# A change to a kernel

A Trainium2 kernel in raw Bass. Each change is traced through the code before it is run; then its result is given, and at the end why.

## The inputs

From the reference program:

~~~python
D_MODEL = 1024
BATCH = 1
SEQ = 256
DEPTH = 1
DEC_BATCH = 8
DEC_SEQ = 1
PAST_LEN = 256
PAGE_SIZE = 128
H_A = 4
DK_A = 128
DV_A = 128
W_A = H_A * DV_A
HGRN_CHUNK = 64
H_B = 4
DK_B = 64
DV_B = 2 * DK_B
QK_B = H_B * 2 * DK_B
W_B = H_B * DV_B
Q_BLOCK = 128
NEG_INF = -1e30
N_EXPERTS = 32
TOP_K = 4
D_FF = D_MODEL
SWIGLU_LIMIT = 7.0
SWIGLU_ALPHA = 1.702
MOE_BLOCK = 128
EPS = 1e-6
IN_SPLITS = (W_A, 2 * W_A, 3 * W_A, 4 * W_A, 4 * W_A + QK_B, 4 * W_A + 2 * QK_B,
             4 * W_A + 2 * QK_B + W_B, 4 * W_A + 2 * QK_B + W_B + D_MODEL)
D_IN = 4 * W_A + 2 * QK_B + W_B + 2 * D_MODEL
kernel_name = 'hgrn2_diffattn_moe_decoder_step'
~~~

The reference program's inputs, by name, type and shape:

~~~text
x_prompt: float32 [1, 256, 1024]
x_sample: float32 [8, 1, 1024]
cache_k: float32 [1, 20, 128, 4, 128]
cache_v: float32 [1, 20, 128, 4, 128]
state_hgrn: float32 [1, 8, 4, 128, 128]
page_table: int32 [8, 2]
c_prompt: float32 [1, 1024]
c_sample: float32 [8, 1024]
w_mod: float32 [1, 1024, 6144]
b_mod: float32 [1, 6144]
g_pre_mix: float32 [1, 1024]
g_post_mix: float32 [1, 1024]
g_pre_ffn: float32 [1, 1024]
g_post_ffn: float32 [1, 1024]
w_in: float32 [1, 1024, 5632]
hgrn_lb: float32 [2, 512]
g_hgrn: float32 [1, 4, 128]
lam_q1: float32 [1, 64]
lam_k1: float32 [1, 64]
lam_q2: float32 [1, 64]
lam_k2: float32 [1, 64]
g_subln: float32 [1, 128]
w_proj_a: float32 [1, 512, 1024]
w_proj_b: float32 [1, 512, 1024]
w_out: float32 [1, 1024, 1024]
w_router: float32 [1, 1024, 32]
b_router: float32 [1, 32]
w_gate_up: float32 [1, 32, 1024, 2048]
b_gate_up: float32 [1, 32, 2048]
w_down: float32 [1, 32, 1024, 1024]
b_down: float32 [1, 32, 1024]
~~~

## The kernel

This version passes the check below. Parts that the changes do not touch are left out, as marked.

~~~python
from contextlib import ExitStack
import numpy as np
import concourse.bass as bass
from concourse import mybir
F32 = mybir.dt.float32
BF16 = mybir.dt.bfloat16
I32 = mybir.dt.int32
U32 = mybir.dt.uint32
ALU = mybir.AluOpType
ACT = mybir.ActivationFunctionType
AX = mybir.AxisListType.X
P = 128
D = 1024
KC = D // P
TP = 256
NS = 8
T = TP + NS
NCH = 3
H = 4
DV = 128
W = H * DV
CHUNK = 64
NHC = TP // CHUNK
PAGE = 128
NPG = 2
PAST = NPG * PAGE
E = 32
TOPK = 4
M = 64
MAXB = E + T * TOPK // M
LIMIT = 7.0
ALPHA = 1.702
EPS = 1e-6
LAM_INIT = 0.2
NEG = -1e30
SLOT = 2048
D_IN = 5632
CONST_WIDTHS = [("ident", 128), ("ones", 128), ("tri", 128), ("iota_slot", M), ("iota_e", E),
                ("causal", 128), ("bias", H * 384), ("scan", T), ("sbias", PAST + 1), ("pair", 32),
                ("selp", 128), ("sels", NS), ("maps", 2), ("lamc", 2), ("onehot_e", E)]
CONST = {}
# ... lines 42 to 45 left out
NCONST = _at
def constants():
    c = np.zeros((P, NCONST), np.float32)
    def put(name, a):
        at, w = CONST[name]
        c[: a.shape[0], at:at + w] = a
# ... lines 52 to 55 left out
    put("iota_slot", np.tile(np.arange(M), (P, 1)))
    put("iota_e", np.tile(np.arange(E), (P, 1)))
    put("causal", ((p[:, None] // CHUNK == p[None, :] // CHUNK) & (p[:, None] <= p[None, :])))
    slopes = 2.0 ** (-8.0 * np.arange(1, H + 1) / H)
    bias = np.zeros((P, H, 384))
    for h in range(H):
        for lo, q0, n in ((0, 0, 128), (128, 128, 256)):
# ... lines 63 to 65 left out
    put("scan", np.tile((np.arange(T) % CHUNK != 0) & (np.arange(T) < TP), (P, 1)))
# ... lines 67 to 75 left out
IN_ORDER = [4, 5, 6, 0, 1, 2, 3, 7, 8, 9, 10]
IN_NAMES = {0: [f"aq{j}" for j in range(4)], 1: [f"af{j}" for j in range(4)], 2: ["va0", "va1", "vas"],
# ... lines 78 to 81 left out
UNITS = [("mod", 0, k) for k in range(KC)]
_mods = [("mod", g, k) for g in (1, 2) for k in range(KC)]
for _u in IN_ORDER:
    for _half in range(2):
        UNITS.append(("in", _u, _half))
        UNITS += _mods[:2]
        _mods = _mods[2:]
UNITS += [("pb", 0), ("pb", 1), ("pa", 0), ("pa", 1)] + [("wo", q) for q in range(4)]
UNIT_AT = {u: n for n, u in enumerate(UNITS)}
AUX_ORDER = ["vt", "mt0"] + [f"xt{k}" for k in range(KC)] + """
    qs tok0 tok1 toks qb0 qb1 qb2 qb3 vbs sc00 sc01 sc10 sc11 sc20 sc21 sc30 sc31
    pt0 pt1 qb4 pt2 qb5 pt3 qb6 ob0 qb7 ob1 ss ob2 ob3 kt0 kt1 pd as0 as1
    kv0 vas kv1 kks kv2 ou00 ou01 kv3 mt1 ou10 ou11 oa0 oa1 oa2 oa3 ou20 ou21 ou30 ou31 mt2
    nb0 nb1 nb2 na0 na1 na2 g1p0 g1p1 g1s0 g1s1""".split()
AUX_ORDER += ([f"h2t{k}" for k in range(KC)] + [f"h2r{c}{i}" for c in range(NCH) for i in range(2)]
              + ["rt0", "rt1", "rt2", "pos", "g2p0", "g2p1", "g2s0", "g2s1"])
AUX = {n: i for i, n in enumerate(AUX_ORDER)}
PROJ_ORDER = [n for u in IN_ORDER for n in IN_NAMES[u]]
PROJ = {n: i for i, n in enumerate(PROJ_ORDER)}
NPROJ = len(PROJ_ORDER)
def build(nc, a, o):
    ctx = ExitStack()
    with ctx:
        def sb(name, shape, dt=F32):
            return ctx.enter_context(nc.sbuf_tensor(name, shape, dt))
        sems = {}
        def S(name):
            if name not in sems:
                sems[name] = ctx.enter_context(nc.semaphore(name))
            return sems[name]
# ... lines 112 to 119 left out
        G = sb("G", [P, 2, D])
        va = sb("va", [P, 2, W])
        vas = sb("vas", [NS, W])
# ... lines 123 to 125 left out
        agT = sb("agT", [P, H, T])
# ... lines 127 to 139 left out
        ybuf = nc.dram_tensor("ybuf", (MAXB * M, D), F32, kind="Internal").ap()
        PB = [ctx.enter_context(nc.psum_tensor(f"PB{i}", [P, 512], F32)) for i in range(8)]
        def C(name, rows=P):
            at, w = CONST[name]
            return cst[0:rows, at:at + w]
        ident = C("ident")
        def late_tile(i, n=H * T):
            return late[:, i * H * T:i * H * T + n]
        AQ, FG, LN, GC, KK, KD, ET, OA, OB = (
            late_tile(i).rearrange("p (h t) -> p h t", h=H) for i in range(9))
        base = 9 * H * T
        SA = late[:, base:base + NHC * W].rearrange("p (c h v) -> p c h v", c=NHC, h=H)
        S0 = late[:, base + 2048:base + 4096].rearrange("p (s b v) -> p s b v", s=2, b=NS)
        QT = late[:, base + 4096:base + 4096 + H * T].rearrange("p (h t) -> p h t", h=H)
        at = base + 4096 + H * T
        KT_ = late[:, at:at + H * T].rearrange("p (h t) -> p h t", h=H)
        ET_rows = late_tile(6, 2 * W).rearrange("p (c n) -> p c n", c=2)
        A_rows = wide[:, 0:2 * W].rearrange("p (c h t) -> p c h t", c=2, h=H)
        def pr(h):
            return gates[:, h * 384:(h + 1) * 384]
# ... lines 160 to 163 left out
        eps = sb("eps", [P, 1])
        VTs = sb("VTs", [P, 72])
        AQf, FGf, LNf, GCf, KKf, KDf, ETf, OAf, OBf = (late_tile(i) for i in range(9))
# ... lines 167 to 171 left out
        vpg = G[:, :, :].rearrange("p s (g n) -> p s g n", g=NPG)
# ... lines 173 to 180 left out
        VT = sb("VT", [P, P])
        VC, VG1, VG2, VLB, VGA, VGB, NV = 0, 72, 80, 88, 96, 100, 101
# ... lines 183 to 203 left out
        assert at <= 640, at
        def sv(n, lo=0, hi=None, rows=P, r0=0):
            s, w = sm[n]
            return small[r0:rows, s + lo:s + (w if hi is None else hi)]
# ... lines 208 to 219 left out
        def slot(i):
            return ring[:, i * SLOT:(i + 1) * SLOT] if i < 4 else late[:, (i - 4) * SLOT:(i - 3) * SLOT]
        def aux(name):
            return PB[5 + AUX[name] % 3]
        rows_of = [P, P, NS]
        def after_unit(n):
            u = UNITS[n]
            if u[0] == "mod":
                return "mod_used", KC * u[1] + u[2] + 1
            if u[0] == "in":
                names = IN_NAMES[u[1]]
                if u[2] == 1:
                    return "proj_full", PROJ[names[-1]] + 1
                return ("proj_full", PROJ[names[1]] + 1) if len(names) == 4 else ("tok_half", 1 if u[1] == 6 else 2)
            if u[0] in ("pb", "pa"):
                return "merge_full", (KC if u[0] == "pa" else 0) + 4 * (u[1] + 1)
            return "yo_full", NCH
# ... lines 237 to 259 left out
            def load_expert(e, u):
                one = slice(e, e + 1) if isinstance(e, int) else bass.ds(e, 1)
                if u < 8:
                    src = a["w_gate_up"][0, one, u * P:(u + 1) * P, :]
                    src = src.rearrange("e p n -> p (e n)")
                    dst = slot(u)
                else:
                    src = a["w_down"][0, one, (u - 8) * 2 * P:(u - 7) * 2 * P, :]
                    src = src.rearrange("e (k p) n -> p (e k) n", p=P)
                    dst = slot(u).rearrange("p (k n) -> p k n", k=2)
                sp.dma_start(dst, src).then_inc(S(f"w{u}_landed"), 16)
# ... lines 271 to 286 left out
        def _(pool):
# ... lines 288 to 309 left out
            pool.wait_ge(S("pg_loaded"), 16)
            def pages(b, dst, cache, sem):
                for g in range(NPG):
                    page = pool.value_load(pgt[0:1, b * NPG + g:b * NPG + g + 1], min_val=0,
                                           max_val=a["cache_k"].shape[1] - 1)
                    src = a[cache][0, bass.ds(page, 1), :, :, :].rearrange("a p h n -> p (a h n)")
                    pool.dma_start(dst[:, b % 2, g, :], src).then_inc(S(f"{sem}{b % 2}_loaded"), 16)
            pool.wait_ge(S("hT_ready"), 1)
            for b in range(NS):
                if b >= 2:
                    pool.wait_ge(S("k_used"), b - 1)
                pages(b, kpg, "cache_k", "k")
            pages(0, vpg, "cache_v", "v")
            pages(1, vpg, "cache_v", "v")
            def next_values(lo):
                for b in (lo, lo + 1):
                    pool.wait_ge(S("v_used"), b - 1)
                    pages(b, vpg, "cache_v", "v")
            for h in range(H):
                pool.wait_ge(S("s0_ready"), h + 1)
                pool.dma_start(st_out[h], S0[:, h % 2, :, :]).then_inc(S(f"s0_{h % 2}_stored"), 16)
                if h == 0:
                    pool.wait_ge(S("state_ready"), 1)
                    pool.dma_start(o[4][0, 0].rearrange("h k v -> k h v"), SA[:, NHC - 1, :, :]).then_inc(S("st_stored"), 16)
                if h + 2 < H:
                    pool.wait_ge(S(f"s0_{h % 2}_stored"), 16)
                    pool.wait_ge(S("osa_used"), h + 1)
                    pool.dma_start(S0[:, h % 2, :, :], st_in[h + 2]).then_inc(S(f"s0_{h % 2}_loaded"), 16)
                if h >= 1:
                    next_values(2 * h)
            pool.wait_ge(S("tab_ready"), 1)
            pool.wait_ge(S("cst_loaded"), 16)
            at, _w = CONST["onehot_e"]
            pool.tensor_copy(sel[:, :], cst[0:96, at:at + 1].to_broadcast([96, M])).then_inc(S("sel_ready"), 1)
            with pool.Fori(1, E) as e:
                first = pool.value_load(tab[0:1, bass.ds(e, 1)], min_val=0, max_val=MAXB)
                pool.wait_ge(S("y_done"), first)
                pool.tensor_copy(sel[:, :], cst[0:96, bass.ds(e + at, 1)].to_broadcast([96, M])).then_inc(S("sel_ready"), 1)
            pool.wait_ge(S("y_all_stored"), 1)
# ... lines 349 to 358 left out
        def _(pe):
            def begin(name):
                if AUX[name] >= 3:
                    pe.wait_ge(S("aux_free"), AUX[name] - 2)
                return aux(name)
            def full(mm):
                mm.then_inc(S("aux_full"), 1)
            def unit(*key):
                n = UNIT_AT[key]
                pe.wait_ge(S(f"piece{n % 4}_landed"), 16 * (n // 4 + 1))
                return slot(n % 4)
            def tr(out, in_, n=P):
                return pe.transpose(out, in_, ident[0:n, 0:n])
            pe.wait_ge(S("small_loaded"), 16 * 8)
            full(tr(begin("vt")[:, 0:NV], vrows[0:NV, :], NV))
            def mod_part(g, k):
                if k == 0:
                    if g:
                        pe.wait_ge(S("mod_free"), g)
                    else:
                        pe.wait_ge(S("cT_ready"), 1)
                w = unit("mod", g, k)
                for j in range(4):
                    mm = pe.matmul(PB[4][32 * j:32 * j + 32, :], cT[:, k, :], w[:, j * 512:(j + 1) * 512],
                                   start=(k == 0), stop=(k == KC - 1))
                mm.then_inc(S("mod_used"), 1)
            mods = [(g, k) for g in (1, 2) for k in range(KC)]
            def two_mods():
                for _ in range(min(2, len(mods))):
                    mod_part(*mods.pop(0))
            def mod_cols(name, g):
                pe.wait_ge(S("mod_free"), g + 1)
                bank = begin(name)
                for q in range(4):
                    mm = tr(bank[:, q * P:(q + 1) * P], mod[:, g, q * P:(q + 1) * P])
                full(mm)
            def proj_bank(name):
                i = PROJ[name]
                if i >= 4:
                    pe.wait_ge(S("proj_free"), i - 3)
                return PB[i % 4]
            def in_T(u, *between):
                for j, name in enumerate(IN_NAMES[u]):
                    w = unit("in", u, j // 2)
                    bank = proj_bank(name)
                    for k in range(KC):
                        mm = pe.matmul(bank[:, 0:T], w[:, k * 256 + (j % 2) * P:k * 256 + (j % 2 + 1) * P], hT[:, k, :],
                                       start=(k == 0), stop=(k == KC - 1))
                    mm.then_inc(S("proj_full"), 1)
                    if j % 2:
                        two_mods()
                    if between:
                        for step in between[j]:
                            step[0](*step[1:])
            def in_tok(u, *between):
                names = IN_NAMES[u]
                banks = [proj_bank(n) for n in names]
                for half in range(2):
# ... lines 417 to 425 left out
                    for j in range(2):
                        for k in range(KC):
                            mm = pe.matmul(banks[2][:, (2 * half + j) * NS:(2 * half + j + 1) * NS],
                                           w[:, k * 256 + j * P:k * 256 + (j + 1) * P],
                                           hT[:, k, TP:T], start=(k == 0), stop=(k == KC - 1))
                    mm.then_inc(S("proj_full" if half else "tok_half"), 1)
                    two_mods()
                    for step in between[3 * half + 2]:
                        step[0](*step[1:])
            def feature_major(prefix, ready, first):
                for k in range(KC):
                    if k == 0:
                        pe.wait_ge(S(ready), 1)
                    bank = begin(f"{prefix}{k}")
                    for c in range(NCH):
                        n = rows_of[c]
                        mm = tr(bank[:, c * P:c * P + n], first[0:n, c, k * P:(k + 1) * P], n)
                    full(mm)
            def keys_to_rows(c):
                bank = begin(f"kt{c}")
                pe.wait_ge(S("hg_k2"), 1)
                for h in range(H):
                    mm = tr(bank[:, h * P:(h + 1) * P], LN[:, h, c * P:(c + 1) * P])
                full(mm)
            def chunk_scores(c):
                bank = begin(f"as{c}")
                pe.wait_ge(S("hg_qk"), 1)
                for h in range(H):
                    mm = pe.matmul(bank[:, h * P:(h + 1) * P], KD[:, h, c * P:(c + 1) * P],
                                   AQ[:, h, c * P:(c + 1) * P], start=True, stop=True)
                full(mm)
            def chunk_update(c):
                bank = begin(f"kv{c}")
                pe.wait_ge(S("k2_rows"), 2)
                pe.wait_ge(S("proj_free"), PROJ["va1"] + 1)
                r = (c % 2) * CHUNK
                for h in range(H):
                    mm = pe.matmul(bank[:, h * P:(h + 1) * P],
                                   ET_rows[r:r + CHUNK, c // 2, h * P:(h + 1) * P],
                                   va[r:r + CHUNK, c // 2, h * P:(h + 1) * P], start=True, stop=True)
                full(mm)
            def out_a(h):
                bank = begin(f"oa{h}")
                pe.wait_ge(S("state_ready"), 1)
                for c in range(2):
                    mm = pe.matmul(bank[:, c * P:(c + 1) * P], va[:, c, h * P:(h + 1) * P],
                                   A_rows[:, c, h, :], start=True, stop=False)
                    for i in range(2):
                        g = 2 * c + i
                        if g:
                            mm = pe.matmul(bank[:, g * CHUNK:(g + 1) * CHUNK], SA[:, g - 1, h, :],
                                           AQ[:, h, g * CHUNK:(g + 1) * CHUNK], start=False, stop=(i == 1))
                full(mm)
            def rows_from(name, src, cols, n):
                bank = begin(name)
                pe.wait_ge(S("proj_free"), PROJ["bq3" if src is QT else "bk3"] + 1)
                if name == "kks":
                    pe.wait_ge(S("kk_ready"), 1)
                for h in range(H):
                    mm = tr(bank[0:n, h * P:(h + 1) * P], src[:, h, cols])
                full(mm)
            def value_rows(name, src):
                bank = begin(name)
                pe.wait_ge(S("proj_free"), PROJ[name] + 1)
                for h in range(H):
                    mm = tr(bank[0:NS, h * P:(h + 1) * P], sv(src, h * NS, (h + 1) * NS))
                full(mm)
            def outer(h):
                for b in range(2):
                    bank = begin(f"ou{h}{b}")
                    pe.wait_ge(S("aux_free"), AUX["kks"] + 1)
                    pe.wait_ge(S("vm_ready"), h + 1)
                    full(pe.matmul(bank[:, :], tok[0:NS, h * P:(h + 1) * P], vm[:, 4 * b:4 * b + 4, :],
                                   start=True, stop=True))
            def out_sample(h):
                pe.wait_ge(S("mod_free"), 3)
                pe.wait_ge(S("s0_ready"), h + 1)
                for b in range(NS):
                    mm = pe.matmul(PB[4][:, h * NS + b:h * NS + b + 1], S0[:, h % 2, b, :],
                                   AQ[:, h, TP + b:TP + b + 1], start=True, stop=True)
                mm.then_inc(S("osa_used"), 1)
            def scores(h, m):
                bank = begin(f"sc{h}{m}")
                pe.wait_ge(S("proj_free"), PROJ["bk3"] + 1)
                q, kk = QT[64 * m:64 * m + 64, h, :], KT_[64 * m:64 * m + 64, h, :]
                pe.matmul(bank[:, 0:P], q[:, 0:P], kk[:, 0:P], start=True, stop=True)
                full(pe.matmul(bank[:, P:3 * P], q[:, P:2 * P], kk[:, 0:2 * P], start=True, stop=True))
            def probs_T(h):
                bank = begin(f"pt{h}")
                pe.wait_ge(S("pd_ready"), h + 1)
                for i in range(3):
                    mm = tr(bank[:, i * P:(i + 1) * P], pr(h)[:, i * P:(i + 1) * P])
                full(mm)
            def out_b(h):
                bank = begin(f"ob{h}")
                pe.wait_ge(S("aux_free"), AUX[f"pt{h}"] + 1)
                pe.wait_ge(S("proj_free"), PROJ["vb1"] + 1)
                v = vb[:, :, h * P:(h + 1) * P]
                pe.matmul(bank[:, 0:P], v[:, 0, :], pr(h)[:, 0:P], start=True, stop=True)
                pe.matmul(bank[:, P:2 * P], v[:, 0, :], pr(h)[:, P:2 * P], start=True, stop=False)
                full(pe.matmul(bank[:, P:2 * P], v[:, 1, :], pr(h)[:, 2 * P:3 * P], start=False, stop=True))
            def query_rows(b):
                bank = begin(f"qb{b}")
                pe.wait_ge(S("aux_free"), AUX["qs"] + 1)
                full(pe.matmul(bank[:, :], ident[0:NS, b:b + 1].to_broadcast([NS, P]), qs_rows[0:NS, :],
                               start=True, stop=True))
            def sample_scores():
                bank = begin("ss")
                pe.wait_ge(S("cst_loaded"), 16)
                pe.wait_ge(S("self_ready"), 1)
                pe.wait_ge(S("k_used"), NS)
                for g in range(NPG):
                    tr(bank[0:64, g * P:(g + 1) * P], sS[:, g, :])
                full(pe.matmul(bank[0:64, PAST:PAST + 1], self_lhs, C("ones")[:, 0:1], start=True, stop=True))
            def sample_probs():
                bank = begin("pd")
                pe.wait_ge(S("pair_ready"), 1)
                for g in range(NPG):
                    pe.matmul(bank[:, g * 32:(g + 1) * 32], sP[:, g * P:(g + 1) * P], sC, start=True, stop=True)
                full(pe.matmul(bank[:, 64:96], sPb, sC, start=True, stop=True))
            def sample_values(b):
                pe.wait_ge(S("mod_free"), 3)
                pe.wait_ge(S("aux_free"), AUX["pd"] + 1)
                pe.wait_ge(S(f"v{b % 2}_loaded"), 32 * (b // 2 + 1))
                for h in range(H):
                    for g in range(NPG):
                        mm = pe.matmul(PB[4][:, 64 + h * NS + b:65 + h * NS + b], vpg[:, b % 2, g, h * P:(h + 1) * P],
                                       sD[:, g * 32 + b * H + h:g * 32 + b * H + h + 1],
                                       start=(g == 0), stop=(g == NPG - 1))
                mm.then_inc(S("v_used"), 1)
            for k in range(KC):
                mod_part(0, k)
            mod_cols("mt0", 0)
            feature_major("xt", "xn_ready", xn)
            pe.wait_ge(S("hT_ready"), 1)
            in_T(4)
            in_T(5)
            in_tok(6, [(rows_from, "qs", QT, slice(TP, T), NS)],
                   [(rows_from, "tok0", KT_, slice(0, P), P)],
                   [(rows_from, "tok1", KT_, slice(P, 2 * P), P)],
                   [(rows_from, "toks", KT_, slice(TP, T), NS), (query_rows, 0)],
                   [(query_rows, 1)], [(query_rows, 2)])
            in_T(0, [(query_rows, 3), (value_rows, "vbs", "vbT")], [(scores, 0, 0)], [(scores, 0, 1)], [(scores, 1, 0)])
            in_T(1, [(scores, 1, 1)], [(scores, 2, 0)], [(scores, 2, 1)], [(scores, 3, 0)])
            in_tok(2, [(scores, 3, 1)], [(probs_T, 0)], [(probs_T, 1)], [(query_rows, 4)], [(probs_T, 2)],
                   [(query_rows, 5)])
            in_T(3, [(probs_T, 3), (query_rows, 6)], [(out_b, 0), (query_rows, 7)], [(out_b, 1), (sample_scores,)],
                 [(out_b, 2), (out_b, 3)])
            in_T(7, [(keys_to_rows, 0), (keys_to_rows, 1)], [(sample_probs,)], [(chunk_scores, 0)], [(chunk_scores, 1)])
            in_T(8, [(chunk_update, 0), (value_rows, "vas", "vaT")],
                 [(chunk_update, 1), (rows_from, "kks", KK, slice(TP, T), NS)],
                 [(chunk_update, 2), (outer, 0)], [(chunk_update, 3), (mod_cols, "mt1", 1)])
            in_T(9, [(out_sample, 0), (outer, 1)], [(out_a, 0), (out_a, 1)],
                 [(out_sample, 1), (out_a, 2), (out_a, 3), (sample_values, 0), (sample_values, 1)],
                 [(outer, 2), (sample_values, 2), (sample_values, 3)])
            in_T(10, [(out_sample, 2), (outer, 3)], [(sample_values, 4), (sample_values, 5)],
                 [(out_sample, 3), (sample_values, 6), (sample_values, 7)], [(mod_cols, "mt2", 2)])
            for xname, sq, ready in (("b", KDf, "sqb_ready"), ("a", ETf, "sqa_ready")):
                pe.wait_ge(S(ready), 1)
                for i in range(3):
                    full(pe.matmul(begin(f"n{xname}{i}")[:, 0:352], C("ones"), sq[:, i * 352:(i + 1) * 352],
                                   start=True, stop=True))
            def branch(name, src, first):
                for s in range(KC):
                    w = unit(name, s // 4)
                    i = first + s
                    if i >= 4:
                        pe.wait_ge(S("merge_free"), i - 3)
                    for h in range(H):
                        mm = pe.matmul(PB[i % 4][:, 0:T], w[:, h * 512 + (s % 4) * P:h * 512 + (s % 4 + 1) * P],
                                       src[:, h, :], start=(h == 0), stop=(h == H - 1))
                    mm.then_inc(S("merge_full"), 1)
            pe.wait_ge(S("proj_free"), NPROJ)
            pe.wait_ge(S("oF_ready"), 1)
            branch("pb", OB, 0)
            def spread(kind, tile, j0):
                for who, sl, n in (("p", C("selp"), P), ("s", C("sels"), NS)):
                    for i in range(2):
                        j = j0 + i
                        mm = pe.matmul(begin(f"{kind}{who}{i}")[0:n, :], sl[32 * j:32 * j + 32, :],
                                       tile[32 * j:32 * j + 32, :], start=True, stop=True, tile_position=(32 * j, 0))
                        full(mm)
            pe.wait_ge(S("grow_ready"), 2)
            spread("g1", mod[:, 1, :], 0)
            pe.wait_ge(S("oF_ready"), 2)
            branch("pa", OA, KC)
            pe.wait_ge(S("merge_free"), 2 * KC)
# ... lines 613 to 650 left out
            def gather():
                for k in range(KC):
                    for c in range(NCH):
                        mm = pe.matmul(PB[3][:, k * M:(k + 1) * M], xn[:, c, k * P:(k + 1) * P],
                                       mo["Pm"][:, c * M:(c + 1) * M], start=(c == 0), stop=(c == NCH - 1))
                mm.then_inc(S("gathered"), 1)
# ... lines 657 to 701 left out
        def _(act):
            chain = {}
            def do(ins, sem="act_link"):
                chain[sem] = chain.get(sem, 0) + 1
                ins.then_inc(S(sem), 1)
                act.wait_ge(S(sem), chain[sem])
# ... lines 708 to 730 left out
            def bank(name):
                i = PROJ[name]
                act.wait_ge(S("proj_full"), i + 1)
                return PB[i % 4]
            def take(dst, name, j, func=ACT.Copy, **kw):
                do(act.activation(dst[:, j, :], bank(f"{name}{j % 8}")[:, 0:T], func, **kw), "proj_free")
            def prompt_exp(h, m):
                i = 2 * h + m
                act.wait_ge(S("s_ready"), i + 1)
                for q, (lo, hi) in enumerate(((0, P), (P, 3 * P))):
                    c = 2 * i + q
                    s = att[h % 2][:, m, lo:hi]
                    do(act.activation(s, s, ACT.Exp, bias=sv("nm", c, c + 1), accum_out=sv("l", c, c + 1)), "p_ready")
            def take_rows(name, dst, sample):
                for c in range(2):
                    do(act.activation(dst[:, c, :], bank(f"{name}{c}")[:, :], ACT.Copy), "proj_free")
                do(act.activation(sample, bank(f"{name}s")[:, 0:32], ACT.Copy), "proj_free")
# ... lines 748 to 782 left out
            act.wait_ge(S("gd_ready"), 1)
            do(act.activation(LN[:, :, 0:TP], LN[:, :, 0:TP], ACT.Exp))
            do(act.activation(sv("egl").rearrange("p (h c) -> p h c", h=H),
                              GC[:, :, CHUNK - 1:TP:CHUNK], ACT.Exp), "egl_ready")
            for j in range(H):
                take(agT, "ag", j)
            act.wait_ge(S("ss_ready"), 1)
            do(act.activation(sP, sP, ACT.Exp, bias=sv("snm", rows=64), accum_out=sv("sl", rows=64)), "sp_ready")
            do(act.activation(OAf, agT[:, :, :].rearrange("p h t -> p (h t)"), ACT.Sigmoid), "gsig_ready")
            act.wait_ge(S("aux_free"), AUX["ob3"] + 1)
            for j in range(KC):
                take(gaT, "ga", j, ACT.Sigmoid)
            for j in range(KC):
                take(gbT, "gb", j, ACT.Sigmoid)
            act.wait_ge(S("ob_ready"), 1)
            do(act.activation(KDf, OBf, ACT.Square), "sqb_ready")
            act.wait_ge(S("oa_ready"), 1)
            do(act.activation(ETf, OAf, ACT.Square), "sqa_ready")
            for i, ms in enumerate((GCf, LNf)):
                act.wait_ge(S("ms_ready"), i + 1)
                do(act.activation(ms, ms, ACT.Sqrt, bias=eps[:, :]), "hrms_ready")
            for c in range(NCH):
                n = rows_of[c]
                act.wait_ge(S("yo_full"), c + 1)
                for i in range(2):
                    do(act.activation(eqt[0:n, 0:512], PB[2 * (c % 2) + i][0:n, :], ACT.Square,
                                      accum_out=sv("y2", 2 * c + i, 2 * c + i + 1, n)), "y2_ready")
                act.wait_ge(S("y2_summed"), c + 1)
                do(act.activation(sv("rs", c, c + 1, n), sv("rs", c, c + 1, n), ACT.Sqrt, scale=1.0 / D,
                                  bias=eps[0:n, :]), "yrms_ready")
            for c in range(NCH):
                n = rows_of[c]
# ... lines 815 to 823 left out
            act.wait_ge(S("gathered"), 1)
            act.activation(mo["xT"], PB[3][:, :], ACT.Copy).then_inc(S("xT_ready"), 1)
            act.wait_ge(S("tab_ready"), 1)
            nblocks = act.value_load(tab[0:1, E:E + 1], min_val=1, max_val=MAXB)
            with act.Fori(0, nblocks) as b:
                act.wait_ge(S("glu_ready"), b + 1)
                act.activation(mo["sig"], mo["glu"], ACT.Sigmoid, scale=ALPHA).then_inc(S("sig_ready"), 1)
                act.wait_ge(S("gathered"), b + 2)
                act.activation(mo["xT"], PB[3][:, :], ACT.Copy).then_inc(S("xT_ready"), 1)
                act.wait_ge(S("actT_done"), b + 1)
                act.activation(mo["actT"], PB[4][:, :], ACT.Copy).then_inc(S("actT_ready"), 1)
                act.wait_ge(S("y_done"), b + 1)
                act.wait_ge(S("y_stored"), b * 32)
                act.activation(mo["y"], PB[2][:, :], ACT.Copy).then_inc(S("y_free"), 1)
                act.wait_ge(S("y_free"), b + 1)
                for half in range(2):
# ... lines 840 to 863 left out
        def _(dve):
            chain = {}
            def do(ins, sem="dve_link"):
                chain[sem] = chain.get(sem, 0) + 1
                ins.then_inc(S(sem), 1)
                dve.wait_ge(S(sem), chain[sem])
            def bank(name):
                dve.wait_ge(S("aux_full"), AUX[name] + 1)
                return aux(name)
            def ts(out, in_, s1, s2, op0, op1=None, sem="dve_link"):
                do(dve.tensor_scalar(out, in_, s1, s2, op0, op1) if op1 is not None
                   else dve.tensor_scalar(out, in_, s1, None, op0), sem)
            def tt(out, x0, x1, op, sem="dve_link"):
                do(dve.tensor_tensor(out, x0, x1, op), sem)
            def stt(out, x0, s, x1, op0, op1, sem="dve_link"):
                do(dve.scalar_tensor_tensor(out, x0, s, x1, op0, op1), sem)
            def copy(out, in_, sem="dve_link"):
                do(dve.tensor_copy(out, in_), sem)
            do(dve.memset(small[:, :], 0.0))
# ... lines 883 to 903 left out
            def mod_rows(g):
                dve.wait_ge(S("mod_used"), KC * (g + 1))
                if g == 0:
                    dve.wait_ge(S("bmod_loaded"), 64)
                do(dve.tensor_tensor(mod[:, g, :], PB[4][:, :], mod[:, g, :], ALU.add), "mod_free")
            def scale_cols(A, b4, kind, gains):
                src = b4.rearrange("p (q j r) -> p j q r", q=4, j=4)[:, 2 * kind:2 * kind + 2, :, 0:9]
                for j in range(2):
                    g = VT[:, gains + 4 * j:gains + 4 * j + 4].unsqueeze(2).to_broadcast([P, 4, 9])
                    stt(A[:, 4 * j:4 * j + 4, :], src[:, j], 1.0, g, ALU.add, ALU.mult)
            def shift_cols(SH, b4, kind):
                src = b4.rearrange("p (q j r) -> p j q r", q=4, j=4)[:, 2 * kind:2 * kind + 2, :, 0:9]
                for j in range(2):
                    copy(SH[:, 4 * j:4 * j + 4, :], src[:, j])
            def free():
                dve.nop().then_inc(S("aux_free"), 1)
            def modulate(prefix, A, SH):
                for k in range(KC):
                    b = bank(f"{prefix}{k}")
                    ts(hT[:, k, 0:TP], b[:, 0:TP], A[:, k, 0:1], SH[:, k, 0:1], ALU.mult, ALU.add)
                    tt(hT[:, k, TP:T], b[:, TP:T], A[:, k, 1:9], ALU.mult)
                    free()
                tt(hT[:, :, TP:T], hT[:, :, TP:T], SH[:, :, 1:9], ALU.add)
                dve.nop().then_inc(S("hT_ready"), 1)
# ... lines 928 to 951 left out
            mod_rows(1)
            def rows_out(name, dst, ready=None):
                copy(dst, bank(name)[0:dst.shape[0], :])
                free()
                if ready:
                    dve.nop().then_inc(S(ready), 1)
            def query(b):
                q = bank(f"qb{b}")
                dve.wait_ge(S(f"k{b % 2}_loaded"), 32 * (b // 2 + 1))
                tt(prod, kpg[:, b % 2, :, :], q[:, :].unsqueeze(1).to_broadcast([P, NPG, W]), ALU.mult)
                free()
                do(dve.tensor_reduce(sS[:, :, 8 * b:8 * b + 8], prod.rearrange("p g (r d) -> p g r d", d=64),
                                     AX, ALU.add))
                dve.nop().then_inc(S("k_used"), 1)
            def biased(h, m):
                i = 2 * h + m
                b = bank(f"sc{h}{m}")
                at, _w = CONST["bias"]
                s = att[h % 2]
                tt(s[:, m, :], b[:, 0:384], cst[:, at + h * 384:at + (h + 1) * 384], ALU.add)
                free()
                for q, (lo, hi) in enumerate(((0, P), (P, 3 * P))):
                    do(dve.tensor_reduce(sv("nm", 2 * i + q, 2 * i + q + 1), s[:, m, lo:hi], AX, ALU.max, negate=True))
                dve.nop().then_inc(S("s_ready"), 1)
            def difference(h):
                s = att[h % 2]
                dve.wait_ge(S("p_ready"), 4 * h + 4)
                do(dve.reciprocal(sv("r", 4 * h, 4 * h + 4), sv("l", 4 * h, 4 * h + 4)))
                ts(sv("r", 4 * h + 2, 4 * h + 4), sv("r", 4 * h + 2, 4 * h + 4), sv("lam", 4, 5), None, ALU.mult)
                for q, (lo, hi) in enumerate(((0, P), (P, 3 * P))):
                    r0, r1 = sv("r", 4 * h + q, 4 * h + q + 1), sv("r", 4 * h + 2 + q, 4 * h + 3 + q)
                    ts(s[:, 0, lo:hi], s[:, 0, lo:hi], r0, None, ALU.mult)
                    stt(pr(h)[:, lo:hi], s[:, 1, lo:hi], r1, s[:, 0, lo:hi], ALU.mult, ALU.add)
                dve.nop().then_inc(S("pd_ready"), 1)
            def probs(h):
                copy(pr(h), bank(f"pt{h}")[:, 0:384])
                free()
            def out_b(h):
                copy(OB[:, h, 0:TP], bank(f"ob{h}")[:, 0:TP])
                free()
            def out_a(h):
                copy(OA[:, h, 0:TP], bank(f"oa{h}")[:, 0:TP])
                free()
# ... lines 995 to 1080 left out
            def chunk_state(c):
                b = bank(f"kv{c}")
                for h in range(H):
                    kv = b[:, h * P:(h + 1) * P]
                    if c == 0:
                        copy(SA[:, 0, h, :], kv)
                    else:
                        i = h * NHC + c
                        stt(SA[:, c, h, :], SA[:, c - 1, h, :], sv("egl", i, i + 1), kv, ALU.mult, ALU.add)
                free()
            def diagonal(h):
                tt(vm, vas[:, h * P:(h + 1) * P].unsqueeze(1).to_broadcast([NS, NS, P]),
                   ident[0:NS, 0:NS].unsqueeze(2).to_broadcast([NS, NS, P]), ALU.mult, "vm_ready")
            def sample_state(h):
                dve.wait_ge(S(f"s0_{h % 2}_loaded"), 16 * (h // 2 + 1))
                for b2 in range(2):
                    b = bank(f"ou{h}{b2}")
                    for i in range(4):
                        s = 4 * b2 + i
                        stt(S0[:, h % 2, s, :], S0[:, h % 2, s, :], FG[:, h, TP + s:TP + s + 1],
                            b[:, i * P:(i + 1) * P], ALU.mult, ALU.add)
                    free()
                dve.nop().then_inc(S("s0_ready"), 1)
            chunk_state(0)
            copy(vas[:, :], bank("vas")[0:NS, :])
            free()
            diagonal(0)
            chunk_state(1)
            dve.wait_ge(S("zero_stored"), 16)
            copy(tok[0:NS, :], bank("kks")[0:NS, :])
            free()
            chunk_state(2)
            sample_state(0)
            chunk_state(3)
            dve.nop().then_inc(S("state_ready"), 1)
            diagonal(1)
            shift_cols(SH2, bank("mt1"), 1)
            free()
            sample_state(1)
            diagonal(2)
            for h in range(H):
                out_a(h)
            sample_state(2)
            diagonal(3)
            sample_state(3)
            tt(OB[:, :, TP:T], sv("vbT").rearrange("p (h b) -> p h b", h=H),
               sD[:, 64:96].rearrange("p (b h) -> p h b", h=H), ALU.mult)
            dve.wait_ge(S("v_used"), NS)
            tt(OB[:, :, TP:T], OB[:, :, TP:T], PB[4][:, 64:64 + H * NS].rearrange("p (h b) -> p h b", h=H), ALU.add)
            dve.nop().then_inc(S("ob_ready"), 1)
            dve.wait_ge(S("osa_used"), H)
            copy(OA[:, :, TP:T], PB[4][:, 0:H * NS].rearrange("p (h b) -> p h b", h=H))
            dve.nop().then_inc(S("oa_ready"), 1)
            scale_cols(A2, bank("mt2"), 0, VG2)
            free()
            dve.wait_ge(S("gpost_loaded"), 64)
            tt(mod[0:64, 1, :], mod[0:64, 1, :], gpost[0:64, :], ALU.mult, "grow_ready")
            tt(mod[64:128, 2, :], mod[64:128, 2, :], gpost[64:128, :], ALU.mult, "grow_ready")
            ts(sv("gsl"), VT[:, VGB:VGB + 1], 1.0 - LAM_INIT, None, ALU.mult)
            for xname, OT, ms, msf in (("b", OB, GC, GCf), ("a", OA, LN, LNf)):
                for i in range(3):
                    cols = slice(i * 352, (i + 1) * 352)
                    ts(msf[:, cols], bank(f"n{xname}{i}")[:, 0:352], 1.0 / DV, None, ALU.mult)
                    free()
                dve.nop().then_inc(S("ms_ready"), 1)
                dve.wait_ge(S("hrms_ready"), 1 if xname == "b" else 2)
                do(dve.reciprocal(msf, msf))
                for h in range(H):
                    g = VT[:, VGA + h:VGA + h + 1] if xname == "a" else sv("gsl")
                    stt(OT[:, h, :], OT[:, h, :], g, ms[:, h, :], ALU.mult, ALU.mult)
                if xname == "a":
                    tt(OT[:, :, :], OT[:, :, :], agT[:, :, :], ALU.mult)
                dve.nop().then_inc(S("oF_ready"), 1)
            for s in range(KC):
                dve.wait_ge(S("merge_full"), s + 1)
                tt(gbT[:, s, :], gbT[:, s, :], PB[s % 4][:, 0:T], ALU.mult, "merge_free")
            def spread_rows(kind):
                for who, i, n in (("p", 0, P), ("s", 1, NS)):
                    for half in range(2):
                        copy(G[0:n, i, half * 512:(half + 1) * 512], bank(f"{kind}{who}{half}")[0:n, :])
                        free()
            spread_rows("g1")
            for s in range(KC):
# ... lines 1164 to 1244 left out
            with dve.Fori(0, nblocks) as b:
                dve.tensor_scalar(sv("grel"), sv("grel"), float(-M), None, ALU.add).then_inc(S("grel_moved"), 1)
                dve.wait_ge(S("grel_moved"), b + 1)
                dve.tensor_tensor(eq3, iota, g3, ALU.is_equal).then_inc(S("eq_ready"), 1)
# ... lines 1249 to 1252 left out
                dve.wait_ge(S("P_ready"), b + 2)
                dve.tensor_scalar(mo["glu"], PB[0][:, :], LIMIT, None, ALU.min).then_inc(S("glu_ready"), 1)
                dve.tensor_scalar(mo["lin"], PB[1][:, :], LIMIT, -LIMIT, ALU.min, ALU.max).then_inc(S("gu_free"), 1)
                dve.wait_ge(S("glu_ready"), b + 1)
                dve.wait_ge(S("gu_free"), b + 1)
# ... lines 1258 to 1278 left out
_INS = ["x_prompt", "x_sample", "cache_k", "cache_v", "state_hgrn", "page_table", "c_prompt", "c_sample",
# ... lines 1280 to 1282 left out
_OUTS = [(1, TP, D), (NS, 1, D), (1, 1, TP, H, DV), (1, 1, TP, H, DV), (1, 1, H, P, DV),
         (1, NS, 1, H, DV), (1, NS, 1, H, DV), (1, NS, H, P, DV)]
def kernel(**inputs):
# ... lines 1286 to 1291 left out
    for name, v in given.items():
        arrays[f"in_{name}"] = v
        aps[name] = nc.dram_tensor(f"in_{name}", v.shape, mybir.dt.from_np(v.dtype), kind="ExternalInput").ap()
    outs = [nc.dram_tensor(f"out_{i}", s, F32, kind="ExternalOutput").ap() for i, s in enumerate(_OUTS)]
# ... lines 1296 to 1299 left out
~~~

## The check

Each version is built for the chip and then run in the instruction-level simulator with its race detector on. The run must end, and the outputs must be finite and agree with the reference within bounds. A version can fail by a data race, a semaphore race, a deadlock, NaN or inf, wrong values, a read of memory that it has not written, or a refusal by the build. The simulator fills memory that was never written with NaN and refuses most reads of bytes that still belong to an earlier tile.

## Change 1, to the kernel above

~~~diff
--- before.py
+++ after.py
@@ -91,8 +91,8 @@
 AUX_ORDER = ["vt", "mt0"] + [f"xt{k}" for k in range(KC)] + """
     qs tok0 tok1 toks qb0 qb1 qb2 qb3 vbs sc00 sc01 sc10 sc11 sc20 sc21 sc30 sc31
     pt0 pt1 qb4 pt2 qb5 pt3 qb6 ob0 qb7 ob1 ss ob2 ob3 kt0 kt1 pd as0 as1
-    kv0 vas kv1 kks kv2 ou00 ou01 kv3 mt1 ou10 ou11 oa0 oa1 oa2 oa3 ou20 ou21 ou30 ou31 mt2
-    nb0 nb1 nb2 na0 na1 na2 g1p0 g1p1 g1s0 g1s1""".split()
+    kv0 vas kv1 kks kv2 ou00 ou01 kv3 mt1 ou10 ou11 oa0 oa1 oa2 oa3 ou20 ou21 nb0 nb1 nb2 ou30 ou31 mt2
+    na0 na1 na2 g1p0 g1p1 g1s0 g1s1""".split()
 AUX_ORDER += ([f"h2t{k}" for k in range(KC)] + [f"h2r{c}{i}" for c in range(NCH) for i in range(2)]
               + ["rt0", "rt1", "rt2", "pos", "g2p0", "g2p1", "g2s0", "g2s1"])
 AUX = {n: i for i, n in enumerate(AUX_ORDER)}
@@ -321,10 +321,9 @@
                 pages(b, kpg, "cache_k", "k")
             pages(0, vpg, "cache_v", "v")
             pages(1, vpg, "cache_v", "v")
-            def next_values(lo):
-                for b in (lo, lo + 1):
-                    pool.wait_ge(S("v_used"), b - 1)
-                    pages(b, vpg, "cache_v", "v")
+            for b in range(2, NS):
+                pool.wait_ge(S("v_used"), b - 1)
+                pages(b, vpg, "cache_v", "v")
             for h in range(H):
                 pool.wait_ge(S("s0_ready"), h + 1)
                 pool.dma_start(st_out[h], S0[:, h % 2, :, :]).then_inc(S(f"s0_{h % 2}_stored"), 16)
@@ -335,8 +334,6 @@
                     pool.wait_ge(S(f"s0_{h % 2}_stored"), 16)
                     pool.wait_ge(S("osa_used"), h + 1)
                     pool.dma_start(S0[:, h % 2, :, :], st_in[h + 2]).then_inc(S(f"s0_{h % 2}_loaded"), 16)
-                if h >= 1:
-                    next_values(2 * h)
             pool.wait_ge(S("tab_ready"), 1)
             pool.wait_ge(S("cst_loaded"), 16)
             at, _w = CONST["onehot_e"]
@@ -499,6 +496,8 @@
                                    start=True, stop=True))
             def out_sample(h):
                 pe.wait_ge(S("mod_free"), 3)
+                if h >= 1:
+                    pe.wait_ge(S("ob_ready"), 1)
                 pe.wait_ge(S("s0_ready"), h + 1)
                 for b in range(NS):
                     mm = pe.matmul(PB[4][:, h * NS + b:h * NS + b + 1], S0[:, h % 2, b, :],
@@ -553,6 +552,11 @@
                                        sD[:, g * 32 + b * H + h:g * 32 + b * H + h + 1],
                                        start=(g == 0), stop=(g == NPG - 1))
                 mm.then_inc(S("v_used"), 1)
+            def head_sums(branch, sq):
+                for i in range(3):
+                    bank = begin(f"n{branch}{i}")
+                    pe.wait_ge(S(f"sq{branch}_ready"), 1)
+                    full(pe.matmul(bank[:, 0:352], C("ones"), sq[:, i * 352:(i + 1) * 352], start=True, stop=True))
             for k in range(KC):
                 mod_part(0, k)
             mod_cols("mt0", 0)
@@ -571,20 +575,15 @@
                    [(query_rows, 5)])
             in_T(3, [(probs_T, 3), (query_rows, 6)], [(out_b, 0), (query_rows, 7)], [(out_b, 1), (sample_scores,)],
                  [(out_b, 2), (out_b, 3)])
-            in_T(7, [(keys_to_rows, 0), (keys_to_rows, 1)], [(sample_probs,)], [(chunk_scores, 0)], [(chunk_scores, 1)])
-            in_T(8, [(chunk_update, 0), (value_rows, "vas", "vaT")],
+            in_T(7, [(keys_to_rows, 0), (keys_to_rows, 1)], [(sample_probs,)],
+                 [(chunk_scores, 0), (sample_values, 0), (sample_values, 1)], [(chunk_scores, 1)])
+            in_T(8, [(chunk_update, 0), (value_rows, "vas", "vaT"), (sample_values, 2), (sample_values, 3)],
                  [(chunk_update, 1), (rows_from, "kks", KK, slice(TP, T), NS)],
-                 [(chunk_update, 2), (outer, 0)], [(chunk_update, 3), (mod_cols, "mt1", 1)])
-            in_T(9, [(out_sample, 0), (outer, 1)], [(out_a, 0), (out_a, 1)],
-                 [(out_sample, 1), (out_a, 2), (out_a, 3), (sample_values, 0), (sample_values, 1)],
-                 [(outer, 2), (sample_values, 2), (sample_values, 3)])
-            in_T(10, [(out_sample, 2), (outer, 3)], [(sample_values, 4), (sample_values, 5)],
-                 [(out_sample, 3), (sample_values, 6), (sample_values, 7)], [(mod_cols, "mt2", 2)])
-            for xname, sq, ready in (("b", KDf, "sqb_ready"), ("a", ETf, "sqa_ready")):
-                pe.wait_ge(S(ready), 1)
-                for i in range(3):
-                    full(pe.matmul(begin(f"n{xname}{i}")[:, 0:352], C("ones"), sq[:, i * 352:(i + 1) * 352],
-                                   start=True, stop=True))
+                 [(chunk_update, 2), (outer, 0), (sample_values, 4), (sample_values, 5)], [(chunk_update, 3), (mod_cols, "mt1", 1)])
+            in_T(9, [(out_sample, 0), (outer, 1), (sample_values, 6), (sample_values, 7)], [(out_a, 0), (out_a, 1)],
+                 [(out_a, 2), (out_a, 3), (out_sample, 1)], [(outer, 2), (head_sums, "b", KDf)])
+            in_T(10, [(out_sample, 2), (outer, 3)], [(mod_cols, "mt2", 2)], [(out_sample, 3)], [])
+            head_sums("a", ETf)
             def branch(name, src, first):
                 for s in range(KC):
                     w = unit(name, s // 4)
@@ -793,14 +792,17 @@
             for j in range(KC):
                 take(gaT, "ga", j, ACT.Sigmoid)
             for j in range(KC):
+                if j == 3:
+                    act.wait_ge(S("ob_ready"), 1)
+                    do(act.activation(KDf, OBf, ACT.Square), "sqb_ready")
+                if j == 5:
+                    act.wait_ge(S("ms_ready"), 1)
+                    do(act.activation(GCf, GCf, ACT.Sqrt, bias=eps[:, :]), "hrms_ready")
                 take(gbT, "gb", j, ACT.Sigmoid)
-            act.wait_ge(S("ob_ready"), 1)
-            do(act.activation(KDf, OBf, ACT.Square), "sqb_ready")
             act.wait_ge(S("oa_ready"), 1)
             do(act.activation(ETf, OAf, ACT.Square), "sqa_ready")
-            for i, ms in enumerate((GCf, LNf)):
-                act.wait_ge(S("ms_ready"), i + 1)
-                do(act.activation(ms, ms, ACT.Sqrt, bias=eps[:, :]), "hrms_ready")
+            act.wait_ge(S("ms_ready"), 2)
+            do(act.activation(LNf, LNf, ACT.Sqrt, bias=eps[:, :]), "hrms_ready")
             for c in range(NCH):
                 n = rows_of[c]
                 act.wait_ge(S("yo_full"), c + 1)
@@ -1101,6 +1103,20 @@
                             b[:, i * P:(i + 1) * P], ALU.mult, ALU.add)
                     free()
                 dve.nop().then_inc(S("s0_ready"), 1)
+            def head_norm(branch, OT, ms, msf):
+                for i in range(3):
+                    cols = slice(i * 352, (i + 1) * 352)
+                    ts(msf[:, cols], bank(f"n{branch}{i}")[:, 0:352], 1.0 / DV, None, ALU.mult)
+                    free()
+                dve.nop().then_inc(S("ms_ready"), 1)
+                dve.wait_ge(S("hrms_ready"), 1 if branch == "b" else 2)
+                do(dve.reciprocal(msf, msf))
+                for h in range(H):
+                    g = VT[:, VGA + h:VGA + h + 1] if branch == "a" else sv("gsl")
+                    stt(OT[:, h, :], OT[:, h, :], g, ms[:, h, :], ALU.mult, ALU.mult)
+                if branch == "a":
+                    tt(OT[:, :, :], OT[:, :, :], agT[:, :, :], ALU.mult)
+                dve.nop().then_inc(S("oF_ready"), 1)
             chunk_state(0)
             copy(vas[:, :], bank("vas")[0:NS, :])
             free()
@@ -1118,39 +1134,27 @@
             free()
             sample_state(1)
             diagonal(2)
-            for h in range(H):
-                out_a(h)
-            sample_state(2)
-            diagonal(3)
-            sample_state(3)
             tt(OB[:, :, TP:T], sv("vbT").rearrange("p (h b) -> p h b", h=H),
                sD[:, 64:96].rearrange("p (b h) -> p h b", h=H), ALU.mult)
             dve.wait_ge(S("v_used"), NS)
             tt(OB[:, :, TP:T], OB[:, :, TP:T], PB[4][:, 64:64 + H * NS].rearrange("p (h b) -> p h b", h=H), ALU.add)
             dve.nop().then_inc(S("ob_ready"), 1)
-            dve.wait_ge(S("osa_used"), H)
-            copy(OA[:, :, TP:T], PB[4][:, 0:H * NS].rearrange("p (h b) -> p h b", h=H))
-            dve.nop().then_inc(S("oa_ready"), 1)
+            for h in range(H):
+                out_a(h)
+            ts(sv("gsl"), VT[:, VGB:VGB + 1], 1.0 - LAM_INIT, None, ALU.mult)
+            sample_state(2)
+            diagonal(3)
+            head_norm("b", OB, GC, GCf)
+            sample_state(3)
             scale_cols(A2, bank("mt2"), 0, VG2)
             free()
             dve.wait_ge(S("gpost_loaded"), 64)
             tt(mod[0:64, 1, :], mod[0:64, 1, :], gpost[0:64, :], ALU.mult, "grow_ready")
             tt(mod[64:128, 2, :], mod[64:128, 2, :], gpost[64:128, :], ALU.mult, "grow_ready")
-            ts(sv("gsl"), VT[:, VGB:VGB + 1], 1.0 - LAM_INIT, None, ALU.mult)
-            for xname, OT, ms, msf in (("b", OB, GC, GCf), ("a", OA, LN, LNf)):
-                for i in range(3):
-                    cols = slice(i * 352, (i + 1) * 352)
-                    ts(msf[:, cols], bank(f"n{xname}{i}")[:, 0:352], 1.0 / DV, None, ALU.mult)
-                    free()
-                dve.nop().then_inc(S("ms_ready"), 1)
-                dve.wait_ge(S("hrms_ready"), 1 if xname == "b" else 2)
-                do(dve.reciprocal(msf, msf))
-                for h in range(H):
-                    g = VT[:, VGA + h:VGA + h + 1] if xname == "a" else sv("gsl")
-                    stt(OT[:, h, :], OT[:, h, :], g, ms[:, h, :], ALU.mult, ALU.mult)
-                if xname == "a":
-                    tt(OT[:, :, :], OT[:, :, :], agT[:, :, :], ALU.mult)
-                dve.nop().then_inc(S("oF_ready"), 1)
+            dve.wait_ge(S("osa_used"), H)
+            copy(OA[:, :, TP:T], PB[4][:, 0:H * NS].rearrange("p (h b) -> p h b", h=H))
+            dve.nop().then_inc(S("oa_ready"), 1)
+            head_norm("a", OA, LN, LNf)
             for s in range(KC):
                 dve.wait_ge(S("merge_full"), s + 1)
                 tt(gbT[:, s, :], gbT[:, s, :], PB[s % 4][:, 0:T], ALU.mult, "merge_free")
~~~

### Trace

1. The diff, hunk by hunk.
   - `AUX_ORDER`: `nb0 nb1 nb2` move ahead of `ou30 ou31 mt2`. The total is unchanged; banks PB5 to PB7 rotate by index.
   - Pool: pages 2 to 7 of `vpg` are loaded before the `S0` loop. `next_values` goes.
   - PE `out_sample`: a wait on `ob_ready` for h >= 1 (PB4).
   - PE `head_sums`: new helper reading `KDf` or `ETf`.
   - PE schedule: `sample_values` moves into in_T(7), (8) and (9), `head_sums("b")` to the end of in_T(9), `mt2` to slot 1 of in_T(10).
   - ACT: the Square of OB goes before gb3 and the Sqrt of GC before gb5. The "a" Sqrt stays at the end.
   - DVE: `head_norm`; the `ob_ready` block goes before `out_a`; head_norm b between `sample_state(2)` and `(3)`; the OA copy after `grow_ready`.

2. Do PE, DVE and `AUX_ORDER` agree? PE fills kv0 vas, kv1 kks, kv2 ou00 ou01, kv3 mt1, ou10 ou11, oa0 oa1, oa2 oa3, ou20 ou21, nb0 nb1 nb2, ou30 ou31, mt2, then na0 to na2. The list has the same order. DVE takes mt1, ou10 ou11, oa0 to oa3, ou20 ou21, nb0 to nb2, ou30 ou31, mt2, na0 to na2. All three agree, so each `aux_free` and `aux_full` count names the intended bank.

3. Pool loop by hand. For b=2 the wait is `v_used` >= 1, met by sample_values(0); b=4 needs 3; b=7 needs 6, met by sample_values(5) in in_T(8) slot 2. Could any of these need an `S0` action that now sits behind them in Pool? Before sample_values(5), PE runs chunk_update(0..2), vas, kks and outer(0). outer(0) needs kks freed and `vm_ready` 1. DVE reaches both through `zero_stored` without a later Pool transfer: the old Pool loop opened on `s0_ready` 1, itself after kks, so the zero store cannot sit behind it. No cycle there.

4. Buffer reuse in `vpg`. pages(b) overwrites slot b%2 after `v_used` >= b-1, meaning sample_values(b-2) finished. The PE wait for b=6 is `v0_loaded` >= 128; four pairs of 16 have been posted by then. The next pair on a semaphore starts only after the earlier wait passed, so partial DMA counts cannot mix. G is written by DVE only in `spread_rows`, after `v_used` 8.

5. Early sample_values(0), in in_T(7) slot 2. It waits `mod_free` 3, pd freed and `v0_loaded` 32. Does DVE issue mod_rows(2) early enough? It is not in the printed text after `chunk_state(0)`; it lies in left-out lines 928 to 951 or 995 to 1080. If it stood after the as1 consumption, PE would hang before chunk_scores(1). Its matmuls end in the eighth input half, u=0, long before as0, and all mod units precede; a late place would be odd, yet this stays unprinted. The sD write before its `free()` is likewise unprinted, but the wait on pd was already the one used.

6. PB4. Old contents: mod sums, read before `mod_free` 3. sample_values writes columns 64 to 95, out_sample columns 0 to 31. Can the `start=True` of one harm the other? The Trainium skill's PSUM page says it clears bits, not data, and each two-step group g=0, g=1 runs with nothing between. Values survive.

7. PB4 collision: DVE reads columns 64 to 95 after `v_used` 8. PE issues out_sample(0) before sample_values(6) and (7); the Trainium skill's TensorE page says MATMULs complete in program order, so out_sample(0) is finished. out_sample(1) waits `ob_ready`, incremented by a nop after `do` has waited for the tt. out_sample(2) and (3) follow. The OA copy waits `osa_used` 4. No overlap in the bank.

8. Could `ob_ready` deadlock out_sample(1)? DVE needs sample_state(1) (ou10, ou11 from slot 0), then `v_used` 8 from slot 0 of in_T(9). PE's oa2 needs ou11 freed, and oa3 needs oa0 freed; DVE does both without out_sample(1). Then out_sample(1) finds `ob_ready` 1 and `s0_ready` 2. It runs.

9. outer(2) and S0. Pool h=0 needs `s0_ready` 1, `state_ready`, `osa_used` 1, then loads slot 0, and sample_state(2) has its 32. Pool h=1 needs `osa_used` 2 from step 8 and loads slot 1 for sample_state(3). vm: diagonal(3) overwrites after sample_state(2) saw ou21 full, so outer(2) has read it.

10. head_sums b. nb0 needs oa3 freed, nb1 ou20, nb2 ou21; DVE frees all three before head_norm b. `sqb_ready` needs ACT to have taken gb0 to gb2, whose matmuls precede, and `ob_ready`. The gb3 matmul precedes head_sums and needs only ga7 freed. No cycle.

11. ACT at j=5 waits `ms_ready` 1 after taking gb3 and gb4. gb4 is filled first in in_T(10), needing gb0 freed. DVE posts `ms_ready` after nb0 to nb2. Then `hrms_ready` 1 releases DVE. PE meanwhile sits at outer(3): ou30 needs nb0 freed, ou31 nb1, `vm_ready` 4 came from diagonal(3) before head_norm. out_sample(2) needs `s0_ready` 3, given. mt2 needs nb2 freed. All met.

12. out_sample(3) needs `s0_ready` 4 from sample_state(3), which needs ou30, ou31 and slot 1 loaded. gb7 and its predecessors need only ACT, which is past j=5. Then na0 waits on `sqa_ready`, after `oa_ready`, after `osa_used` 4. The tail runs.

13. Data overwritten early. KDf: chunk_scores reads KD in in_T(7), before sample_values(7), which `ob_ready` follows. GCf: the ACT `egl` read precedes the Square on ACT, and DVE writes after nb0 full, so it is ordered. FG, AQ and S0 are other ranges, so sample_state(3) and out_sample(3) keep their inputs. OB: the Square has read it before nb is full, and DVE rescales after all three sums; prompt columns were written by `out_b` beforehand. gsl is written before its first use.

14. Does `oF_ready` 1, now earlier than sample_state(3), expose anything? PE reads it only after in_T(10) and `proj_free` NPROJ. Expert loads into `late` by SP have waits in left-out lines 271 to 286; if they rely on merges, PE order still covers out_sample(3). `grow_ready` writes follow mt2 full, so mt2's transposes have read mod.

15. Engines and operands: every moved instruction keeps its form, Pool touches no PSUM, and no shapes grow.

16. Weighing: no fault follows from the printed lines. The riskiest new access is the DVE read of PB4[64:96] beside out_sample, closed by `pe.wait_ge(S("ob_ready"), 1)` and PE completion order. Residual doubt is the unseen place of mod_rows(2) and the SP waits. The forecast is a pass.

Verdict before the run: it passes the check (chance of passing: 86 in 100).

### Result

The version passed the check.

## Why change 1 passed

A near version failed with a data race:

~~~text
PsumBankConflict: PSUM bank conflict (core 0): DVE READ(PB4) and the earlier PE WRITE(PB4) both use PSUM bank 4, partitions 0-31, and nothing orders them: the earlier instruction is PE instruction #708 and engine DVE is only synchronized with PE instructions through #697.
Prior Instruction I-1813 :  PE Matmult out=[dt.float32@PB4_set+10:[[512, 128], [1, 1]]] in=[dt.float32@late_set+522:[[16384, 128], [1, 1]], dt.float32@late_set+12832:[[16384, 128], [1, 128]]] start_tensor_calc=True stop_tensor_calc=True tile_size=(128, 128) tile_position=(0, 0) 
[cut]
~~~

From that version to this one:

~~~diff
--- before.py
+++ after.py
@@ -497,4 +497,6 @@
             def out_sample(h):
                 pe.wait_ge(S("mod_free"), 3)
+                if h >= 1:
+                    pe.wait_ge(S("ob_ready"), 1)
                 pe.wait_ge(S("s0_ready"), h + 1)
                 for b in range(NS):
@@ -580,5 +582,5 @@
                  [(chunk_update, 2), (outer, 0), (sample_values, 4), (sample_values, 5)], [(chunk_update, 3), (mod_cols, "mt1", 1)])
             in_T(9, [(out_sample, 0), (outer, 1), (sample_values, 6), (sample_values, 7)], [(out_a, 0), (out_a, 1)],
-                 [(out_sample, 1), (out_a, 2), (out_a, 3)], [(outer, 2), (head_sums, "b", KDf)])
+                 [(out_a, 2), (out_a, 3), (out_sample, 1)], [(outer, 2), (head_sums, "b", KDf)])
             in_T(10, [(out_sample, 2), (outer, 3)], [(mod_cols, "mt2", 2)], [(out_sample, 3)], [])
             head_sums("a", ETf)
@@ -1133,6 +1135,4 @@
             sample_state(1)
             diagonal(2)
-            out_a(0)
-            out_a(1)
             tt(OB[:, :, TP:T], sv("vbT").rearrange("p (h b) -> p h b", h=H),
                sD[:, 64:96].rearrange("p (b h) -> p h b", h=H), ALU.mult)
@@ -1140,6 +1140,6 @@
             tt(OB[:, :, TP:T], OB[:, :, TP:T], PB[4][:, 64:64 + H * NS].rearrange("p (h b) -> p h b", h=H), ALU.add)
             dve.nop().then_inc(S("ob_ready"), 1)
-            out_a(2)
-            out_a(3)
+            for h in range(H):
+                out_a(h)
             ts(sv("gsl"), VT[:, VGB:VGB + 1], 1.0 - LAM_INIT, None, ALU.mult)
             sample_state(2)
~~~

The easiest break is in PB4. DVE adds columns 64 to 95 into `OB` after `v_used` 8, while PE still owes out_sample(1) to (3) in columns 0 to 31 of that bank. `dve.wait_ge(S("v_used"), NS)` covers only what PE finished up to sample_values(7), out_sample(0) included.

The near version had no wait there, and `s0_ready` 2 comes before the DVE read. The message names a PE write at `PB4_set+10`, which is h=1, b=2 in `h * NS + b`. Its inputs agree: 264 + 256 + 2 = 522 in AQ, and 11552 + 1024 + 256 = 12832 in S0. So it is out_sample(1), unordered with a DVE read. That read is the add: the reads of the mod sums precede `mod_free` 3, which out_sample waits for, and the `OA` copy waits for `osa_used` 4. The columns are disjoint. The rule, from the message and the Trainium skill's PSUM page, is that two engines may not use one bank and quadrant unordered.

`pe.wait_ge(S("ob_ready"), 1)` now places out_sample(1) to (3) after the read. The moves give a second order: oa3 needs oa0 freed, DVE frees oa0 after `ob_ready`, and out_sample(1) follows oa3. Either protection alone was not run. The wait closes no cycle, because outer(1) and sample_values(7), which DVE needs before it posts `ob_ready`, are issued earlier. The `OA` copy is ordered by its own wait for `osa_used` 4.

On a chip. No chip run of this version is shown, and a pass in the simulator leaves that open.

The trace in hindsight. The forecast was right. Step 7 decided it: out_sample(0) is complete before `v_used` 8, the later ones wait for `ob_ready`, and the `OA` copy waits for `osa_used` 4. Step 8 showed that the new wait cannot deadlock, and noted that oa3 needs oa0 freed without using it as a second ordering. The recounts of bank reuse in steps 10 to 12 hold. Steps 3, 5 and 14 leaned partly on left-out lines: the zero store, the place of mod_rows(2) and the `sD` write, and the SP waits. The pass settles these for the simulator only.

To carry over. When matmuls into a PSUM bank are moved near another engine's read of that bank, list every PE write still due there and find the wait that orders each against the read, even when the columns are disjoint.
